# A change to a kernel

A Trainium2 kernel in Tile for eight cores. Each change is traced through the code before it is run; then its result is given, and at the end why.

## The inputs

From the reference program:

~~~python
D_MODEL = 1024
BATCH = 1
SEQ = 256
DEPTH = 2
N_RET_HEADS = 4
RET_QK_DIM = D_MODEL // N_RET_HEADS
RET_V_DIM = 2 * RET_QK_DIM
RET_QK_TOTAL = N_RET_HEADS * RET_QK_DIM
RET_V_TOTAL = N_RET_HEADS * RET_V_DIM
RET_IN_WIDTH = 2 * RET_QK_TOTAL + 2 * RET_V_TOTAL
RET_CHUNK = 128
ROPE_BASE = 10000.0
POOL_WINDOWS = (2, 4, 8, 16)
POOL_GROUPS = len(POOL_WINDOWS)
POOL_GROUP_WIDTH = D_MODEL // POOL_GROUPS
D_FF = ((8 * D_MODEL // 3 + 255) // 256) * 256
N_EXPERTS = 8
TOP_K = 2
D_FF_EXPERT = 7 * D_MODEL // 2
MOE_BLOCK = 256
N_MOD = 6
EPS = 1e-6
N_A = (DEPTH + 1) // 2
N_B = DEPTH // 2
kernel_name = 'hybrid_retention_pool_moe_adaln'
_drawn_inputs = setup_float32
def setup_float32(seed: int = 0) -> dict:
    key = jax.random.key(0)
    ks = jax.random.split(key, 24)
    f32 = jnp.float32
    nrm = lambda k, shape, s: jax.random.normal(k, shape, f32) * s
    D = D_MODEL
    return {
        'x': nrm(ks[0], (BATCH, SEQ, D), 1.0),
        'c': nrm(ks[1], (BATCH, D), 1.0),
        'ada_w': nrm(ks[2], (DEPTH, D, N_MOD * D), 0.5 * D ** -0.5),
        'ada_b': nrm(ks[3], (DEPTH, N_MOD * D), 0.01),
        'norm_gain': 1.0 + nrm(ks[4], (DEPTH, 2, D), 0.05),
        'ret_w_in': nrm(ks[5], (N_A, D, RET_IN_WIDTH), D ** -0.5),
        'ret_gn_gain': 1.0 + nrm(ks[6], (N_A, RET_V_TOTAL), 0.05),
        'ret_w_out': nrm(ks[7], (N_A, RET_V_TOTAL, D), RET_V_TOTAL ** -0.5),
        'ffn_w_gate': nrm(ks[8], (N_A, D, D_FF), D ** -0.5),
        'ffn_w_up': nrm(ks[9], (N_A, D, D_FF), D ** -0.5),
        'ffn_w_down': nrm(ks[10], (N_A, D_FF, D), D_FF ** -0.5),
        'pool_w': nrm(ks[11], (N_B, POOL_GROUPS, POOL_GROUP_WIDTH, POOL_GROUP_WIDTH), POOL_GROUP_WIDTH ** -0.5),
        'pool_b': nrm(ks[12], (N_B, POOL_GROUPS, POOL_GROUP_WIDTH), 0.01),
        'pool_scale': 1.0 + nrm(ks[13], (N_B, D), 0.1),
        'moe_router': nrm(ks[14], (N_B, D, N_EXPERTS), D ** -0.5),
        'moe_w_gate': nrm(ks[15], (N_B, N_EXPERTS, D, D_FF_EXPERT), D ** -0.5),
        'moe_w_up': nrm(ks[16], (N_B, N_EXPERTS, D, D_FF_EXPERT), D ** -0.5),
        'moe_w_down': nrm(ks[17], (N_B, N_EXPERTS, D_FF_EXPERT, D), D_FF_EXPERT ** -0.5),
        'final_norm_gain': 1.0 + nrm(ks[18], (D,), 0.05),
    }
def setup_float32(seed=0):
    import zlib
    import numpy as np
    out = dict(_drawn_inputs(seed))
    spreads = {}
    factors = {'ada_b': 3.062, 'ret_gn_gain': 5.315, 'pool_b': 23.048, 'pool_scale': 2.676}
    for name, (base, spread) in spreads.items():
        noise = np.random.default_rng([zlib.crc32(name.encode()), seed]).standard_normal(out[name].shape)
        drawn = base * np.exp(spread * noise) if base else spread * noise
        out[name] = __import__('jax').numpy.asarray(drawn.astype(out[name].dtype))
    for name, factor in factors.items():
        out[name] = (out[name] * factor).astype(out[name].dtype)
    return out
def setup_inputs():
    return {k: jnp.asarray(v).astype(jnp.bfloat16) for k, v in setup_float32(0).items()}
~~~

## The kernel

This version passes the check below.

~~~python
import numpy as np
import ml_dtypes
import concourse.bass as bass
from concourse import mybir
A8 = ("core_a", "core_b", "hbm")
BF = mybir.dt.bfloat16
F32 = mybir.dt.float32
ALU = mybir.AluOpType
ACT = mybir.ActivationFunctionType
AX = mybir.AxisListType
G8 = [list(range(8))]
EPS = 1e-6
def input_shard_spec():
    return {
        "ret_gn_gain": (None, A8),
        "ret_w_out": (None, A8, None),
        "ffn_w_gate": (None, None, A8),
        "ffn_w_up": (None, None, A8),
        "ffn_w_down": (None, A8, None),
        "pool_w": (None, ("core_a", "core_b"), None, "hbm"),
        "pool_b": (None, ("core_a", "core_b"), "hbm"),
        "pool_scale": (None, A8),
        "moe_router": (None, A8, None),
        "moe_w_gate": (None, A8, None, None),
        "moe_w_up": (None, A8, None, None),
        "moe_w_down": (None, A8, None, None),
    }
def _consts():
    bf = ml_dtypes.bfloat16
    half = 128
    inv = 10000.0 ** (-np.arange(half, dtype=np.float64) / half)
    ang = inv[:, None] * np.arange(256)[None, :]
    cs = np.concatenate([np.cos(ang), np.cos(ang), np.sin(ang), np.sin(ang)], axis=1)
    ident = np.eye(128)
    lstrict = np.triu(np.ones((128, 128)), 1)
    iota = np.tile(np.arange(128)[None, :], (128, 1))
    zsel = np.zeros((128, 240))
    for p in range(128):
        zsel[p, 112 + 4 * (p % 16)] = 1.0
    x3sel = np.zeros((128, 2, 64))
    for r in range(8):
        for a in range(16):
            x3sel[r * 16 + a, r % 2, a * 4 + r // 2] = 1.0
    x3w = np.zeros((128, 2, 192))
    x3w[:, :, 64:128] = x3sel
    qsum = np.zeros((128, 128))
    for p in range(128):
        for q in range(128):
            if p // 4 == q // 4:
                qsum[p, q] = 1.0
    shared_a = np.concatenate([ident], axis=1)
    shared_b = cs
    shared_c = np.concatenate([lstrict, iota, zsel, x3w.reshape(128, 384), qsum], axis=1)
    t = np.arange(256)
    dec = np.zeros((4, 128, 2, 256))
    band = np.zeros((4, 128, 2, 256))
    for h in range(4):
        lg = np.log1p(-(2.0 ** (-5.0 - h)))
        w = (2, 4, 8, 16)[h]
        for j in range(256):
            d = np.where(t >= j, np.exp(lg * np.maximum(t - j, 0)), 0.0) / 16.0
            dec[h, j % 128, j // 128] = d
            b = np.where((t >= j) & (t - j < w), 1.0 / np.minimum(t + 1.0, w), 0.0)
            b[j] -= 1.0
            band[h, j % 128, j // 128] = b
    oh = np.zeros((8, 128, 8))
    for k in range(8):
        oh[k, :, k] = 1.0
    f = lambda a: np.ascontiguousarray(a.astype(bf))
    return dict(a=f(shared_a), b=f(shared_b), c=f(shared_c), dec=f(dec), band=f(band),
                oh=np.ascontiguousarray(oh.astype(np.float32)))
def kernel(tc, ins, outs):
    E = mybir.EngineType
    with tc.manual_schedule(engines={E.PE, E.Activation, E.DVE, E.Pool, E.SP}):
        _kernel(tc, ins, outs)
def _kernel(tc, ins, outs):
    nc = tc.nc
    E = mybir.EngineType
    C = _consts()
    T = {k: nc.inline_tensor(v, name="cst_" + k) for k, v in C.items()}
    SYNC = mybir.DependencyInfo(mybir.DependencyClass.Sync, mybir.DependencyReason.DATA)
    with (tc.sbuf_pool(name="main", bufs=1) as P, tc.sbuf_pool(name="wts", bufs=18) as W,
          tc.psum_pool(name="ps", bufs=7) as PS):
        def blk():
            return W.tile([128, 4096], BF, tag="w8", name="w8")
        def bank(dtype=F32):
            return PS.tile([128, 512 if dtype == F32 else 1024], dtype, tag="b", name="bk")
        def mm(out, l, r, start, stop):
            nc.tensor.matmul(out, lhsT=l, rhs=r, start=start, stop=stop)
        def tl(shape, dt, name, tag=None, bufs=None):
            if tag is None:
                return P.tile(shape, dt, name=name)
            return P.tile(shape, dt, tag=tag, bufs=bufs, name=name)
        def t1(shape, dt, name):
            return tl(shape, dt, name, "t1", 10)
        def t2(shape, dt, name):
            return tl(shape, dt, name, "t2", 4)
        def th(shape, dt, name):
            return tl(shape, dt, name, "thb", 6)
        V, A, G = nc.vector, nc.scalar, nc.gpsimd
        c8 = tl([8, 128], BF, "c8")
        A.dma_start(out=c8[:], in_=ins["c"].rearrange("o (a f) -> (o a) f", a=8))
        ident = tl([128, 128], BF, "ident")
        A.dma_start(out=ident[:], in_=T["a"][:, :])
        rows = tl([128, 128], BF, "rows")
        G.dma_start(out=rows[0:96], in_=ins["ada_b"].rearrange("l (m f) -> (l m) f", f=128))
        G.dma_start(out=rows[96:128], in_=ins["norm_gain"].rearrange("l j (s f) -> (l j s) f", f=128))
        stream = []
        lim = [4 * 256]
        def sload(out, in_):
            i = nc.sync.dma_start(out=out, in_=in_)
            kb = 2 * int(np.prod(out.shape)) // 1024
            stream.append((i, kb))
            tot = 0
            for n in range(len(stream) - 1, -1, -1):
                tot += stream[n][1]
                if tot > lim[0] and n < len(stream) - 1:
                    tc.add_manual_dep(i.ins, stream[n][0].ins.name, SYNC, reason="stream depth")
                    break
            return i
        def part_(t, o, n, **kw):
            v = t[:, o:o + n]
            return v.rearrange("p (a f) -> p a f", **kw) if kw else v
        def kload(dst, src, pieces):
            n = dst.shape[1]
            st = n // pieces
            for i in range(pieces):
                sload(dst[:, i * st:(i + 1) * st], src[:, i * st:(i + 1) * st])
        adv = [ins["ada_w"][l].rearrange("(kc p) f -> p kc f", p=128) for l in range(2)]
        BX = blk()
        xf = part_(BX, 0, 2048, a=2)
        xsrc = ins["x"][0].rearrange("(c p) f -> p c f", p=128)
        kload(xf, xsrc, 2)
        pid = nc.sync.partition_id()
        hid = nc.sync.snap(pid // 2)
        B0 = blk()
        aA = part_(B0, 0, 2048, a=8)
        kload(aA, adv[0][:, :, bass.ds(pid * 256, 256)], 2)
        win = ins["ret_w_in"][0].rearrange("(kc p) f -> p kc f", p=128)
        B1 = blk()
        wq, wk = part_(B1, 0, 2048, a=8), part_(B1, 2048, 2048, a=8)
        kload(wq, win[:, :, bass.ds(hid * 256, 256)], 2)
        kload(wk, win[:, :, bass.ds(hid * 256 + 1024, 256)], 2)
        cs = part_(B0, 2048, 1024, a=4)
        sload(cs, T["b"].rearrange("p (a f) -> p a f", a=4))
        B2 = blk()
        wvg = part_(B2, 0, 4096, a=8)
        for i in range(2):
            sload(wvg[:, i * 4:i * 4 + 4, 0:256], win[:, i * 4:i * 4 + 4, bass.ds(pid * 256 + 2048, 256)])
            sload(wvg[:, i * 4:i * 4 + 4, 256:512], win[:, i * 4:i * 4 + 4, bass.ds(pid * 256 + 4096, 256)])
        dec = part_(B0, 3072, 512, a=2)
        sload(dec, T["dec"][bass.ds(hid, 1)].rearrange("o p c f -> (o p) c f"))
        xin = tl([128, 2, 128], BF, "xin")
        lim[0] = 6 * 128 + 16
        BB = blk()
        aB = part_(BB, 0, 4096, a=8)
        kload(aB, adv[0][:, :, bass.ds(pid * 512 + 2048, 512)], 8)
        B3 = blk()
        wo = part_(B3, 0, 2048, a=2)
        for i in range(4):
            sload(wo[:, i // 2, (i % 2) * 512:(i % 2) * 512 + 512], ins["ret_w_out"][0].rearrange("(c p) f -> p c f", p=128)[:, i // 2, (i % 2) * 512:(i % 2) * 512 + 512])
        sload(xin[:], xsrc[:, :, bass.ds(pid * 128, 128)])
        BC, BD = blk(), blk()
        aC = part_(BC, 0, 4096, a=8)
        kload(aC, adv[1][:, :, bass.ds(pid * 768, 512)], 8)
        aD = part_(BD, 0, 2048, a=8)
        kload(aD, adv[1][:, :, bass.ds(pid * 768 + 512, 256)], 4)
        B4, B5, B6 = blk(), blk(), blk()
        fg = part_(B4, 0, 2816, a=8)
        kload(fg, ins["ffn_w_gate"][0].rearrange("(kc p) f -> p kc f", p=128), 4)
        fu = part_(B5, 0, 2816, a=8)
        kload(fu, ins["ffn_w_up"][0].rearrange("(kc p) f -> p kc f", p=128), 4)
        fd = part_(B6, 0, 3072, a=3)
        fds = ins["ffn_w_down"][0, 0:256].rearrange("(c p) f -> p c f", p=128)
        for i in range(4):
            sload(fd[:, i // 2, (i % 2) * 512:(i % 2) * 512 + 512], fds[:, i // 2, (i % 2) * 512:(i % 2) * 512 + 512])
        sload(fd[0:96, 2], ins["ffn_w_down"][0, 256:352])
        pw = tl([128, 2, 128], BF, "pw")
        sload(pw[:], ins["pool_w"][0, 0].rearrange("(c p) f -> p c f", p=128))
        band = tl([128, 2, 256], BF, "band")
        sload(band[:], T["band"][bass.ds(hid, 1)].rearrange("o p c f -> (o p) c f"))
        rw = tl([128, 8], BF, "rw")
        sload(rw[:], ins["moe_router"][0])
        cc_ = tl([128, 1008], BF, "cc_")
        sload(cc_[:], T["c"][:, :])
        lstrict, iota = cc_[:, 0:128], cc_[:, 128:256]
        zsel, qsum = cc_[:, 256:496], cc_[:, 880:1008]
        x3w = cc_[:, 496:880].rearrange("p (h f) -> p h f", h=2)
        qsf = tl([128, 128], F32, "qsf")
        WG = ins["moe_w_gate"][0, 0].rearrange("(kc p) f -> p kc f", p=128)
        WU = ins["moe_w_up"][0, 0].rearrange("(kc p) f -> p kc f", p=128)
        WD = ins["moe_w_down"][0, 0].rearrange("(b p) f -> p b f", p=128)
        NG = 7
        moe_w = []
        def load_moe(g):
            tg, tu, td = (part_(blk(), 0, 4096, a=a) for a in (8, 8, 4))
            if g < 2:
                kload(tg, WG[:, :, g * 512:g * 512 + 512], 8)
                kload(tu, WU[:, :, g * 512:g * 512 + 512], 8)
                for b in range(4):
                    for h in range(2):
                        sload(td[:, b, h * 512:h * 512 + 512], WD[:, g * 4 + b, h * 512:h * 512 + 512])
            else:
                kload(tg, WG[:, :, g * 512:g * 512 + 512], 4)
                kload(tu, WU[:, :, g * 512:g * 512 + 512], 4)
                kload(td, WD[:, g * 4:g * 4 + 4, :], 4)
            moe_w.append((tg, tu, td))
        for g in range(2):
            load_moe(g)
        rows2 = tl([4, 128], BF, "rows2")
        G.dma_start(out=rows2[0:2], in_=ins["ret_gn_gain"].rearrange("o (b f) -> (o b) f", b=2))
        G.dma_start(out=rows2[2:3], in_=ins["pool_b"].rearrange("o g f -> (o g) f"))
        G.dma_start(out=rows2[3:4], in_=ins["pool_scale"][:, :])
        zz = tl([128, 512], BF, "zz")
        V.memset(zz[:], 0.0)
        ones = tl([128, 128], BF, "ones")
        V.memset(ones[:], 1.0)
        epst = tl([128, 1], F32, "epst")
        V.memset(epst[:], EPS)
        dmy = tl([128, 1], F32, "dmy")
        pidv = V.partition_id()
        slot0 = V.snap((pidv // 2) * 2)
        pidt = nc.tensor.partition_id()
        slotp = nc.tensor.snap((pidt // 2) * 2)
        wm = PS.tile([128, 512], F32, tag="wm", bufs=1, name="wm")
        def warm(n):
            for _ in range(n):
                mm(wm[:], zz[:, 0:128], zz[:], True, True)
        def table(f):
            A.activation(dmy[:], epst[:], f)
        def exchange(items, sems=1):
            outs_ = [it[0] for it in items]
            with tc.collective(replica_groups=G8, shared_outs=outs_, sems=sems) as cc:
                tot = [0] * sems
                dst = [[] for _ in range(sems)]
                for it in items:
                    d, s_, kind, pat = it[:4]
                    k = it[4] if len(it) > 4 else 0
                    tot[k] += cc.remote_dma_broadcast_einops(d, s_, remote_sem=cc.sems[k], **{kind: pat})
                    dst[k].append(d)
                for k in range(sems):
                    cc.wait_inc(cc.sems[k], tot[k], acquire=dst[k])
        table(ACT.Silu)
        cact = tl([8, 128], BF, "cact")
        A.activation(cact[:], c8[:], ACT.Silu)
        table(ACT.Sqrt)
        warm(5)
        tp = bank(BF)
        nc.tensor.transpose(tp[:, 0:8], cact[:], ident[0:8, 0:8])
        ccol = tl([128, 8], BF, "ccol")
        V.tensor_copy(out=ccol[:], in_=tp[:, 0:8])
        tp2 = bank(BF)
        nc.tensor.transpose(tp2[:, 0:128], rows[:], ident[:])
        cols = tl([128, 132], F32, "cols")
        V.tensor_copy(out=cols[:, 0:128], in_=tp2[:, 0:128])
        warm(3)
        mods = tl([128, 12, 8], F32, "mods")
        modf = mods[:].rearrange("p m s -> p (m s)")
        own = tl([128, 12], F32, "own")
        def mod_mm(ws, name):
            pm = bank()
            i = 0
            for w in ws:
                for b in range(w.shape[2] // 128):
                    for kc in range(8):
                        mm(pm[:, i:i + 1], w[:, kc, b * 128:b * 128 + 128], ccol[:, kc:kc + 1], kc == 0, kc == 7)
                    i += 1
            t = tl([128, i], F32, name)
            V.tensor_copy(out=t[:], in_=pm[:, 0:i])
            r = tl([128, 8, i], F32, name + "r")
            return t, r
        def mod_finish(r, c0, n):
            V.tensor_add(out=modf[:, c0:c0 + 8 * n], in0=r[:].rearrange("p r j -> p (r j)"), in1=cols[:, c0:c0 + 8 * n])
            m0, m1 = c0 // 8, c0 // 8 + n
            V.tensor_copy(out=own[:, m0:m1], in_=mods[:, m0:m1, bass.ds(pidv, 1)].rearrange("p m o -> p (m o)"))
        def acol(l, m, gi, name):
            a = tl([128, 8], F32, name)
            V.scalar_tensor_tensor(out=a[:], in0=mods[:, l * 6 + m], scalar=1.0,
                                   in1=cols[:, 96 + gi * 8:104 + gi * 8], op0=ALU.add, op1=ALU.mult)
            return a
        def pick(a, name):
            o = tl([128, 1], F32, name)
            V.tensor_copy(out=o[:], in_=a[:, bass.ds(pidv, 1)])
            return o
        ssq = tl([128, 2], F32, "ssq")
        sqx = tl([128, 2, 1024], BF, "sqx", "hn", 1)
        ssh = tl([128, 2], F32, "ssh")
        A.activation(sqx[:, 0, 0:512], xf[:, 0, 0:512], ACT.Square, accum_out=ssq[:, 0:1])
        V.scalar_tensor_tensor(out=sqx[:, 0, 512:1024], in0=xf[:, 0, 512:1024], scalar=1.0, in1=xf[:, 0, 512:1024], op0=ALU.mult, op1=ALU.mult,
                               accum_out=ssh[:, 0:1])
        A.activation(sqx[:, 1, 0:512], xf[:, 1, 0:512], ACT.Square, accum_out=ssq[:, 1:2])
        V.scalar_tensor_tensor(out=sqx[:, 1, 512:1024], in0=xf[:, 1, 512:1024], scalar=1.0, in1=xf[:, 1, 512:1024], op0=ALU.mult, op1=ALU.mult,
                               accum_out=ssh[:, 1:2])
        V.tensor_add(out=ssq[:], in0=ssq[:], in1=ssh[:])
        sdx = tl([128, 2], F32, "sdx")
        A.activation(sdx[:], ssq[:], ACT.Sqrt, bias=epst[:], scale=1.0 / 1024)
        mA, mAr = mod_mm([aA], "mA")
        exchange([(mAr[:], mA[:], "repeat", "R p f -> S p R f")])
        rsx = tl([128, 2], F32, "rsx")
        V.reciprocal(out=rsx[:], in_=sdx[:])
        for c in range(2):
            V.tensor_scalar(out=xf[:, c], in0=xf[:, c], scalar1=rsx[:, c:c + 1], scalar2=None, op0=ALU.mult)
        warm(3)
        tps = [bank(BF) for _ in range(4)]
        for c in range(2):
            for kc in range(8):
                nc.tensor.transpose(tps[kc % 4][:, (kc // 4) * 256 + c * 128:(kc // 4) * 256 + c * 128 + 128], xf[:, c, kc * 128:kc * 128 + 128], ident[:])
        mod_finish(mAr, 0, 2)
        a1 = acol(0, 1, 0, "a1")
        hn = tl([128, 8, 256], BF, "hn1", "hn", 1)
        for kc in range(8):
            src = tps[kc % 4][:, (kc // 4) * 256:(kc // 4) * 256 + 256]
            if kc % 2 == 0:
                V.tensor_scalar(out=hn[:, kc], in0=src, scalar1=a1[:, kc:kc + 1], scalar2=modf[:, kc:kc + 1], op0=ALU.mult, op1=ALU.add)
            else:
                A.activation(hn[:, kc], src, ACT.Identity, scale=a1[:, kc:kc + 1], bias=modf[:, kc:kc + 1])
        table(ACT.Silu)
        bq, bk_, bv0, bv1 = bank(), bank(), bank(), bank()
        qk = t2([128, 2, 2, 256], BF, "qk")
        m1 = t2([128, 2, 2, 256], BF, "m1")
        m2 = t2([128, 2, 2, 256], BF, "m2")
        rq = t2([128, 2, 2, 256], BF, "rq")
        for z, (bb, w) in enumerate(((bq, wq), (bk_, wk))):
            for b in range(2):
                for kc in range(8):
                    mm(bb[:, b * 256:b * 256 + 256], w[:, kc, b * 128:b * 128 + 128], hn[:, kc, :], kc == 0, kc == 7)
            A.copy(out=qk[:, z].rearrange("p a f -> p (a f)"), in_=bb[:])
            V.tensor_mul(out=m1[:, z], in0=qk[:, z], in1=cs[:, 0:2])
            V.tensor_mul(out=m2[:, z], in0=qk[:, z], in1=cs[:, 2:4])
            V.tensor_sub(out=rq[:, z, 0], in0=m1[:, z, 0], in1=m2[:, z, 1])
            V.tensor_add(out=rq[:, z, 1], in0=m2[:, z, 0], in1=m1[:, z, 1])
        vs = t1([128, 2, 256], BF, "vs")
        sg = t1([128, 2, 256], BF, "sg")
        pt = tl([128, 384], BF, "pt")
        for c, bb in enumerate((bv0, bv1)):
            for kc in range(8):
                mm(bb[:], hn[:, kc, c * 128:c * 128 + 128], wvg[:, kc, :], kc == 0, kc == 7)
            V.tensor_copy(out=vs[:, c], in_=bb[:, 0:256])
            A.activation(sg[:, c], bb[:, 256:512], ACT.Silu)
            if c == 0:
                bs = bank()
                for d in range(2):
                    mm(bs[:, 0:256], rq[:, 1, d, 0:128], rq[:, 0, d, :], d == 0, d == 1)
                for d in range(2):
                    mm(bs[:, 256:384], rq[:, 1, d, 128:256], rq[:, 0, d, 128:256], d == 0, d == 1)
                V.tensor_mul(out=pt[:, 0:256], in0=bs[:, 0:256], in1=dec[:, 0])
                V.tensor_mul(out=pt[:, 256:384], in0=bs[:, 256:384], in1=dec[:, 1, 128:256])
        bo = [bank(), bank()]
        mm(bo[0][:, 0:256], pt[:, 0:128], vs[:, 0, :], True, True)
        mm(bo[1][:, 0:256], pt[:, 128:256], vs[:, 0, :], True, False)
        mm(bo[1][:, 0:256], pt[:, 256:384], vs[:, 1, :], False, True)
        gst = tl([128, 4], F32, "gst")
        osq = t1([128, 2, 256], BF, "osq")
        for c in range(2):
            V.tensor_reduce(out=gst[:, c:c + 1], in_=bo[c][:, 0:256], axis=AX.X, op=ALU.add)
        for c in range(2):
            A.activation(osq[:, c], bo[c][:, 0:256], ACT.Square, accum_out=gst[:, 2 + c:3 + c])
        table(ACT.Sqrt)
        gsr = tl([128, 8, 4], F32, "gsr")
        mB, mBr = mod_mm([aB], "mB")
        exchange([(gsr[:], gst[:], "repeat", "R p f -> S p R f"),
                  (mBr[:], mB[:], "repeat", "R p f -> S p R f", 1)], sems=2)
        tpx = bank(BF)
        nc.tensor.transpose(tpx[:, 0:4], rows2[:], ident[0:4, 0:4])
        V.tensor_copy(out=cols[:, 128:132], in_=tpx[:, 0:4])
        tp3 = bank(BF)
        for c in range(2):
            nc.tensor.transpose(tp3[:, c * 128:c * 128 + 128], xin[:, c, :], ident[:])
        x0 = tl([128, 256], F32, "x0", "x", 3)
        V.tensor_copy(out=x0[:], in_=tp3[:, 0:256])
        warm(9)
        gsu = tl([128, 4], F32, "gsu")
        V.tensor_add(out=gsu[:], in0=gsr[:, bass.ds(slot0, 1), :].rearrange("p o f -> p (o f)"),
                     in1=gsr[:, bass.ds(slot0 + 1, 1), :].rearrange("p o f -> p (o f)"))
        gm2 = tl([128, 2], F32, "gm2")
        V.scalar_tensor_tensor(out=gm2[:], in0=gsu[:, 0:2], scalar=1.0 / 512 / 512, in1=gsu[:, 0:2], op0=ALU.mult, op1=ALU.mult)
        gva = tl([128, 2], F32, "gva")
        V.scalar_tensor_tensor(out=gva[:], in0=gsu[:, 2:4], scalar=1.0 / 512, in1=gm2[:], op0=ALU.mult, op1=ALU.subtract)
        V.tensor_scalar(out=gva[:], in0=gva[:], scalar1=0.0, scalar2=None, op0=ALU.max)
        gsd = tl([128, 2], F32, "gsd")
        A.activation(gsd[:], gva[:], ACT.Sqrt, bias=epst[:])
        grs = tl([128, 2], F32, "grs")
        V.reciprocal(out=grs[:], in_=gsd[:])
        gnb = tl([128, 2], F32, "gnb")
        V.scalar_tensor_tensor(out=gnb[:], in0=gsu[:, 0:2], scalar=-1.0 / 512, in1=grs[:], op0=ALU.mult, op1=ALU.mult)
        on = t1([128, 2, 256], BF, "on")
        yt = t1([128, 2, 256], BF, "yt")
        y = t1([128, 2, 256], BF, "y")
        A.activation(on[:, 1], bo[1][:, 0:256], ACT.Identity, scale=grs[:, 1:2], bias=gnb[:, 1:2])
        V.tensor_scalar(out=on[:, 0], in0=bo[0][:, 0:256], scalar1=grs[:, 0:1], scalar2=gnb[:, 0:1], op0=ALU.mult, op1=ALU.add)
        by_ = [bank(BF), bank(BF)]
        for c in range(2):
            V.tensor_mul(out=yt[:, c], in0=on[:, c], in1=sg[:, c])
            for b in range(2):
                nc.tensor.transpose(by_[b][:, c * 128:c * 128 + 128], yt[:, c, b * 128:b * 128 + 128], ident[:])
        V.tensor_scalar(out=y[:, 0], in0=by_[0][:, 0:256], scalar1=cols[:, 128:129], scalar2=None, op0=ALU.mult)
        A.activation(y[:, 1], by_[1][:, 0:256], ACT.Copy, scale=cols[:, 129:130])
        mod_finish(mBr, 16, 4)
        a2 = acol(0, 4, 1, "a2")
        a2o = pick(a2, "a2o")
        x0a = t1([128, 256], F32, "x0a")
        V.tensor_scalar(out=x0a[:], in0=x0[:], scalar1=a2o[:], scalar2=None, op0=ALU.mult)
        ga2 = tl([128, 1], F32, "ga2")
        V.tensor_mul(out=ga2[:], in0=own[:, 2:3], in1=a2o[:])
        ub1 = tl([128, 258], BF, "ub1")
        V.tensor_copy(out=ub1[:, 256:258], in_=own[:, 3:4].broadcast_to([128, 2]))
        def proj_rs(chunks, tag, extra=[], sems=1, mid=None):
            part = tl([128, 8, 256], BF, "pa" + tag, "part", 1)
            rec = tl([128, 8, 256], BF, "re" + tag, "rec", 1)
            n = len(chunks)
            def seg(bb, b, i0, i1):
                for i in range(i0, i1):
                    mm(bb[:, 0:256], chunks[i][0][:, b * 128:b * 128 + 128], chunks[i][1], i == 0, i == n - 1)
            pre = {}
            for b in range(4):
                pre[b] = bank()
                seg(pre[b], b, 0, n - 1)
            for b in range(8):
                bb = pre[b] if b in pre else bank()
                seg(bb, b, n - 1 if b in pre else 0, n)
                if b % 2 == 0:
                    V.tensor_copy(out=part[:, b], in_=bb[:, 0:256])
                else:
                    A.copy(out=part[:, b], in_=bb[:, 0:256])
            exchange([(rec[:], part[:], "rearrange", "R p S f -> S p R f")] + extra, sems=sems)
            if mid:
                mid()
            bb = bank()
            for r in range(8):
                mm(bb[:, 0:256], ident[:], rec[:, r, :], r == 0, r == 7)
            return bb
        FB = ((0, 128), (128, 128), (256, 96))
        mm1 = {}
        def mid_o():
            mm1["t"] = mod_mm([aC, aD], "mC")
            warm(3)
        bb = proj_rs([(wo[:, 0], y[:, 0]), (wo[:, 1], y[:, 1])], "o", mid=mid_o)
        mC, mCr = mm1["t"]
        def residual_send(bb, g, ga, xo, xa, ub, w, tag, extra=[]):
            xn = tl([128, 256], F32, "x" + tag, "x", 3)
            V.scalar_tensor_tensor(out=xn[:], in0=bb[:, 0:256], scalar=g, in1=xo[:], op0=ALU.mult, op1=ALU.add)
            V.scalar_tensor_tensor(out=ub[:, 0:256], in0=bb[:, 0:256], scalar=ga, in1=xa[:], op0=ALU.mult, op1=ALU.add)
            sq = th([128, 256], BF, "sq" + tag)
            A.activation(sq[:], xn[:], ACT.Square)
            ps = bank()
            for c in range(2):
                mm(ps[:, c:c + 1], sq[:, c * 128:c * 128 + 128], ones[:, 0:1], True, True)
            ss = tl([128, 2], F32, "ss" + tag)
            V.tensor_copy(out=ss[:], in_=ps[:, 0:2])
            ur = tl([128, 8, w], BF, "ur" + tag, "ur", 1)
            sr = tl([128, 8, 2], F32, "sr" + tag)
            exchange([(ur[:], ub[:], "repeat", "R p f -> S p R f"),
                      (sr[:], ss[:], "repeat", "R p f -> S p R f", 1)] + extra, sems=2 + len(extra))
            return xn, ur, sr
        def rstd_cols(sr, tag):
            sm = tl([128, 2], F32, "sm" + tag)
            V.tensor_reduce(out=sm[:], in_=sr[:].rearrange("p r f -> p f r"), axis=AX.X, op=ALU.add)
            sd = tl([128, 2], F32, "sd" + tag)
            A.activation(sd[:], sm[:], ACT.Sqrt, bias=epst[:], scale=1.0 / 1024)
            rs = tl([128, 2], F32, "rs" + tag)
            V.reciprocal(out=rs[:], in_=sd[:])
            return rs
        def row_bc(cols_, n, out, eng):
            bb = bank()
            for i in range(n):
                dg = th([128, 128], BF, "dg")
                V.tensor_scalar(out=dg[:], in0=ident[:], scalar1=cols_[:, i:i + 1], scalar2=None, op0=ALU.mult)
                mm(bb[:, i * 128:i * 128 + 128], ones[:], dg[:], True, True)
            eng(out=out, in_=bb[:, 0:n * 128])
        st3 = {}
        stt = tl([128, 26], F32, "stt")
        def mid_f1():
            mod_finish(mCr, 48, 6)
            a3 = acol(1, 1, 2, "a3")
            a4 = acol(1, 4, 3, "a4")
            a3o, a4o = pick(a3, "a3o"), pick(a4, "a4o")
            xa = t1([128, 256], F32, "x1a")
            V.tensor_scalar(out=xa[:], in0=x1_[0][:], scalar1=a3o[:], scalar2=None, op0=ALU.mult)
            ga = tl([128, 1], F32, "ga3")
            V.tensor_mul(out=ga[:], in0=own[:, 5:6], in1=a3o[:])
            gs = tl([128, 1], F32, "gs")
            V.tensor_mul(out=gs[:], in0=own[:, 8:9], in1=cols[:, 131:132])
            gb = tl([128, 1], F32, "gb")
            V.tensor_mul(out=gb[:], in0=gs[:], in1=cols[:, 130:131])
            rwf = tl([128, 8], F32, "rwf")
            V.tensor_scalar(out=rwf[:], in0=rw[:], scalar1=a4o[:], scalar2=None, op0=ALU.mult)
            rws = tl([128, 8], F32, "rws")
            V.tensor_copy(out=rws[:], in_=rw[:])
            identf = tl([128, 128], F32, "identf")
            V.tensor_copy(out=identf[:], in_=ident[:])
            st3.update(a4o=a4o, xa=xa, ga=ga, gb=gb, gs=gs, rwf=rwf, rws=rws, identf=identf)
        x1_ = []
        x1, ur, sr = residual_send(bb, own[:, 2:3], ga2[:], x0, x0a, ub1, 258, "1",
                                   [(mCr[:], mC[:], "repeat", "R p f -> S p R f", 2)])
        warm(3)
        x1_.append(x1)
        rs2 = rstd_cols(sr, "n2")
        rsb = t1([128, 256], F32, "rsb")
        act = tl([128, 3, 256], BF, "fact")
        fb = tl([128, 3, 2], F32, "fb")
        for b, (f0, fn) in enumerate(FB):
            bgt, but = bank(), bank()
            for kc in range(8):
                mm(bgt[0:fn, 0:257], fg[:, kc, f0:f0 + fn], ur[:, kc, 0:257], kc == 0, kc == 7)
            if b == 0:
                row_bc(rs2, 2, rsb[:], A.copy)
                table(ACT.Silu)
            V.tensor_copy(out=fb[0:fn, b, 0:1], in_=bgt[0:fn, 256:257])
            tg_ = t1([128, 256], F32, "tg_")
            V.tensor_mul(out=tg_[0:fn], in0=bgt[0:fn, 0:256], in1=rsb[0:fn])
            sl_ = t1([128, 256], F32, "sl_")
            A.activation(sl_[0:fn], tg_[0:fn], ACT.Silu, bias=fb[0:fn, b, 0:1])
            if b == 0:
                mid_f1()
            for kc in range(8):
                mm(but[0:fn, 0:257], fu[:, kc, f0:f0 + fn], ur[:, kc, 0:257], kc == 0, kc == 7)
            V.tensor_copy(out=fb[0:fn, b, 1:2], in_=but[0:fn, 256:257])
            tu_ = t1([128, 256], F32, "tu_")
            V.tensor_mul(out=tu_[0:fn], in0=but[0:fn, 0:256], in1=rsb[0:fn])
            V.scalar_tensor_tensor(out=act[0:fn, b], in0=tu_[0:fn], scalar=fb[0:fn, b, 1:2], in1=sl_[0:fn], op0=ALU.add, op1=ALU.mult)
        table(ACT.Sqrt)
        warm(1)
        def mid_f():
            warm(6)
            a4o, gs, rws = st3["a4o"], st3["gs"], st3["rws"]
            shb = th([128, 128], F32, "shb") if False else tl([128, 128], F32, "shb")
            V.tensor_copy(out=shb[:], in_=own[:, 9:10].broadcast_to([128, 128]))
            a4r = tl([128, 128], F32, "a4r")
            row_bc(a4o, 1, a4r[:], A.copy)
            gsr_ = tl([128, 128], F32, "gsr_")
            row_bc(gs, 1, gsr_[:], A.copy)
            for c in range(2):
                V.tensor_mul(out=pw[:, c], in0=pw[:, c], in1=gsr_[:])
            bsh = bank()
            mm(bsh[:, 0:8], shb[:], rws[:], True, True)
            V.tensor_copy(out=stt[:, 18:26], in_=bsh[:, 0:8])
            st3.update(a4r=a4r)
        bb = proj_rs([(fd[:, 0], act[:, 0]), (fd[:, 1], act[:, 1]), (fd[0:96, 2], act[0:96, 2])], "f", mid=mid_f)
        ub2 = tl([128, 256], BF, "ub2")
        x2, ur, sr = residual_send(bb, own[:, 5:6], st3["ga"][:], x1, st3["xa"], ub2, 256, "2")
        x2b = t1([128, 256], F32, "x2b")
        V.tensor_scalar(out=x2b[:], in0=x2[:], scalar1=st3["gb"][:], scalar2=None, op0=ALU.add)
        bxt = bank()
        for c in range(2):
            mm(bxt[:, c * 128:c * 128 + 128], x2b[:, c * 128:c * 128 + 128], st3["identf"][:], True, True)
        x2t = t1([128, 256], F32, "x2t")
        A.copy(out=x2t[:], in_=bxt[:, 0:256])
        warm(2)
        bz = [bank(), bank()]
        for c in range(2):
            for kc in range(2):
                mm(bz[c][:, 0:128], ur[:, bass.ds(slotp + kc, 1), c * 128:c * 128 + 128].rearrange("p o f -> p (o f)"),
                   pw[:, kc, :], kc == 0, kc == 1)
        rs3 = rstd_cols(sr, "n3")
        zt = th([128, 256], BF, "zt")
        V.tensor_scalar(out=zt[:, 0:128], in0=bz[0][:, 0:128], scalar1=rs3[:, 0:1], scalar2=None, op0=ALU.mult)
        A.activation(zt[:, 128:256], bz[1][:, 0:128], ACT.Copy, scale=rs3[:, 1:2])
        bf_ = bank()
        mm(bf_[:, 0:128], zt[:, 0:128], band[:, 0, 0:128], True, True)
        mm(bf_[:, 128:256], zt[:, 0:128], band[:, 0, 128:256], True, False)
        mm(bf_[:, 128:256], zt[:, 128:256], band[:, 1, 128:256], False, True)
        bt_ = bank()
        mm(bt_[:, 0:128], band[:, 0, 0:128], zt[:, 0:128], True, True)
        mm(bt_[:, 128:256], band[:, 0, 128:256], zt[:, 0:128], True, False)
        mm(bt_[:, 128:256], band[:, 1, 128:256], zt[:, 128:256], False, True)
        x3 = tl([128, 256], F32, "x3", "x", 3)
        V.tensor_add(out=x3[:], in0=bf_[:, 0:256], in1=x2b[:])
        x3t = t1([128, 2, 128], F32, "x3t")
        V.tensor_add(out=x3t[:].rearrange("p c f -> p (c f)"), in0=bt_[:, 0:256], in1=x2t[:])
        sq4 = th([128, 2, 128], BF, "sq4")
        for c in range(2):
            A.activation(sq4[:, c], x3t[:, c], ACT.Square, accum_out=stt[:, 16 + c:17 + c])
        bl = bank()
        for c in range(2):
            mm(bl[:, c * 8:c * 8 + 8], x3[:, c * 128:c * 128 + 128], st3["rwf"][:], True, True)
        utx = t1([128, 4, 128], BF, "utx")
        for c in range(2):
            V.tensor_mul(out=utx[:, c], in0=x3t[:, c], in1=st3["a4r"][:])
        V.tensor_copy(out=stt[:, 0:16], in_=bl[:, 0:16])
        V.tensor_copy(out=utx[:, 2:4], in_=x3t[:])
        str_ = tl([128, 8, 26], F32, "str_")
        h4 = tl([128, 8, 2, 128], BF, "h4", "hn", 1)
        xr = tl([128, 2, 128], BF, "xr")
        exchange([(str_[:], stt[:], "repeat", "R p f -> S p R f", 0),
                  (h4[:], utx[:, 0:2], "repeat", "R p c f -> S p R c f", 1)]
                 + [(xr[:, c], utx[:, 2 + c], "rearrange", "R (S a) f -> S (R a) f", 2) for c in range(2)], sems=3)
        lim[0] = 5 * 256
        for g in range(2, 6):
            load_moe(g)
        g2bc = tl([128, 1024], F32, "g2bc", "ur", 1)
        for hh in range(2):
            row_bc(mods[:, 11, hh * 4:hh * 4 + 4], 4, g2bc[:, hh * 512:hh * 512 + 512], A.copy)
        warm(3)
        sm = tl([128, 26], F32, "sm4")
        V.tensor_reduce(out=sm[:], in_=str_[:].rearrange("p r f -> p f r"), axis=AX.X, op=ALU.add)
        sd4 = tl([128, 2], F32, "sd4")
        A.activation(sd4[:], sm[:, 16:18], ACT.Sqrt, bias=epst[:], scale=1.0 / 1024)
        table(ACT.Silu)
        rs4 = tl([128, 2], F32, "rs4")
        V.reciprocal(out=rs4[:], in_=sd4[:])
        lg = tl([128, 2, 8], F32, "lg")
        mx = tl([128, 2, 8], F32, "mx")
        for c in range(2):
            V.scalar_tensor_tensor(out=lg[:, c], in0=sm[:, c * 8:c * 8 + 8], scalar=rs4[:, c:c + 1], in1=sm[:, 18:26],
                                   op0=ALU.mult, op1=ALU.add)
        for c in range(2):
            V.max(out=mx[:, c], in_=lg[:, c])
        le = lg[:, :, bass.ds(pidv, 1)].rearrange("p c o -> p (c o)")
        maskb = tl([128, 2], BF, "maskb")
        V.tensor_tensor(out=maskb[:], in0=le, in1=mx[:, :, 1], op=ALU.is_ge)
        bp_ = bank()
        mm(bp_[:, 0:1], lstrict, maskb[:, 0:1], True, True)
        mm(bp_[:, 1:2], lstrict, maskb[:, 1:2], True, False)
        mm(bp_[:, 1:2], ones[:], maskb[:, 0:1], False, True)
        mm(bp_[0:1, 2:3], ones[:, 0:1], maskb[:, 0:1], True, False)
        mm(bp_[0:1, 2:3], ones[:, 0:1], maskb[:, 1:2], False, True)
        posm = tl([128, 2], F32, "posm")
        big = tl([128, 2], F32, "big")
        V.tensor_scalar(out=big[:], in0=maskb[:], scalar1=-1000.0, scalar2=1000.0, op0=ALU.mult, op1=ALU.add)
        V.tensor_add(out=posm[:], in0=bp_[:, 0:2], in1=big[:])
        Gr = th([128, 2, 128], BF, "Gr")
        for c in range(2):
            V.tensor_scalar(out=Gr[:, c], in0=iota, scalar1=posm[:, c:c + 1], scalar2=rs4[:, c:c + 1],
                            op0=ALU.is_equal, op1=ALU.mult)
        warm(4)
        bh = [bank() for _ in range(4)]
        he = tl([128, 8, 128], BF, "he", "he", 1)
        for r in range(8):
            src = bh[r // 2][:, (r % 2) * 128:(r % 2) * 128 + 128]
            for c in range(2):
                mm(src, h4[:, r, c, :], Gr[:, c], c == 0, c == 1)
        for r in (0, 2, 1, 3, 4, 6, 5, 7):
            src = bh[r // 2][:, (r % 2) * 128:(r % 2) * 128 + 128]
            if (r // 2) % 2 == 0:
                V.tensor_scalar(out=he[:, r], in0=src, scalar1=mods[:, 9, r:r + 1], scalar2=None, op0=ALU.add)
            else:
                A.activation(he[:, r], src, ACT.Identity, bias=mods[:, 9, r:r + 1])
        own_n = tl([1, 2], F32, "own_n")
        V.tensor_scalar(out=own_n[:, 0:1], in0=bp_[0:1, 2:3], scalar1=128.5, scalar2=None, op0=ALU.is_ge)
        V.tensor_scalar(out=own_n[:, 1:2], in0=bp_[0:1, 2:3], scalar1=192.5, scalar2=None, op0=ALU.is_ge)
        cnt = tl([1, 1], mybir.dt.int32, "cnt")
        V.tensor_add(out=cnt[:], in0=own_n[:, 0:1], in1=own_n[:, 1:2])
        df = tl([128, 2], F32, "df")
        V.tensor_sub(out=df[:], in0=mx[:, :, 0], in1=mx[:, :, 1])
        tnh = tl([128, 2], F32, "tnh")
        A.activation(tnh[:], df[:], ACT.Tanh, scale=0.5)
        ist = tl([128, 2], F32, "ist")
        V.tensor_tensor(out=ist[:], in0=le, in1=mx[:, :, 0], op=ALU.is_ge)
        V.tensor_scalar(out=ist[:], in0=ist[:], scalar1=1.0, scalar2=-0.5, op0=ALU.mult, op1=ALU.add)
        gt = tl([128, 2], F32, "gt")
        V.tensor_mul(out=gt[:], in0=ist[:], in1=tnh[:])
        V.tensor_scalar(out=gt[:], in0=gt[:], scalar1=0.5, scalar2=None, op0=ALU.add)
        Gg = th([128, 2, 128], BF, "Gg")
        for c in range(2):
            V.tensor_scalar(out=Gg[:, c], in0=iota, scalar1=posm[:, c:c + 1], scalar2=gt[:, c:c + 1],
                            op0=ALU.is_equal, op1=ALU.mult)
        def overflow(C2):
            pos2 = tl([128, 2], F32, "pos2", "pos2", 1)
            V.tensor_scalar(out=pos2[:], in0=posm[:], scalar1=-float(128), scalar2=None, op0=ALU.add)
            G2 = th([128, 2, 128], BF, "G2")
            for c in range(2):
                V.tensor_scalar(out=G2[:, c, 0:C2], in0=iota[:, 0:C2], scalar1=pos2[:, c:c + 1], scalar2=rs4[:, c:c + 1],
                                op0=ALU.is_equal, op1=ALU.mult)
            he2 = tl([128, 8, 128], BF, "he2", "he", 1)
            for r in range(8):
                bb = bank()
                for c in range(2):
                    mm(bb[:, 0:C2], h4[:, r, c, :], G2[:, c, 0:C2], c == 0, c == 1)
                if r % 2:
                    V.tensor_scalar(out=he2[:, r, 0:C2], in0=bb[:, 0:C2], scalar1=mods[:, 9, r:r + 1], scalar2=None, op0=ALU.add)
                else:
                    A.activation(he2[:, r, 0:C2], bb[:, 0:C2], ACT.Identity, bias=mods[:, 9, r:r + 1])
            G2g = th([128, 2, 128], BF, "G2g")
            GT2 = th([128, 2, 128], BF, "GT2")
            bb = bank(BF)
            for c in range(2):
                V.tensor_scalar(out=G2g[:, c, 0:C2], in0=iota[:, 0:C2], scalar1=pos2[:, c:c + 1], scalar2=gt[:, c:c + 1],
                                op0=ALU.is_equal, op1=ALU.mult)
                nc.tensor.transpose(bb[0:C2, c * 128:c * 128 + 128], G2g[:, c, 0:C2], ident[:])
            V.tensor_copy(out=GT2[0:C2].rearrange("p c f -> p (c f)"), in_=bb[0:C2, 0:256])
            order = [1, 2, 3, 4, 5, 6, 0]
            ov_w = dict(enumerate(moe_w))
            ov_a = {}
            o0, o1 = bank(), bank()
            def down2(n):
                ac_, td_ = ov_a[order[n]], ov_w[order[n]][2]
                for b in range(4):
                    st_, sp_ = (n == 0 and b == 0), (n == NG - 1 and b == 3)
                    mm(o0[0:C2], ac_[:, b * C2:b * C2 + C2], td_[:, b, 0:512], st_, sp_)
                    mm(o1[0:C2], ac_[:, b * C2:b * C2 + C2], td_[:, b, 512:1024], st_, sp_)
            for n, g in enumerate(order):
                tg, tu, td = ov_w[g]
                bgt, but = bank(), bank()
                for bb, w in ((bgt, tg), (but, tu)):
                    for b in range(4):
                        for kc in range(8):
                            mm(bb[:, b * C2:b * C2 + C2], w[:, kc, b * 128:b * 128 + 128], he2[:, kc, 0:C2], kc == 0, kc == 7)
                sl = t2([128, 512], F32, "sl2")
                A.activation(sl[:, 0:4 * C2], bgt[:, 0:4 * C2], ACT.Silu)
                ac = tl([128, 512], BF, "ac2", "ac", 3)
                V.tensor_mul(out=ac[:, 0:4 * C2], in0=sl[:, 0:4 * C2], in1=but[:, 0:4 * C2])
                ov_a[g] = ac
                if n > 0:
                    down2(n - 1)
                if n == 1:
                    tg, tu, td = moe_w[1]
                    G.dma_start(out=tg, in_=WG[:, :, 0:512])
                    G.dma_start(out=tu, in_=WU[:, :, 0:512])
                    G.dma_start(out=td, in_=WD[:, 0:4, :])
                    ov_w[0] = (tg, tu, td)
            down2(NG - 1)
            ys2 = t2([128, 1024], BF, "ys2")
            for hh, oo in enumerate((o0, o1)):
                V.tensor_mul(out=ys2[0:C2, hh * 512:hh * 512 + 512], in0=oo[0:C2], in1=g2bc[0:C2, hh * 512:hh * 512 + 512])
            for hh in range(2):
                for c in range(2):
                    bb = bank()
                    mm(bb[:], GT2[0:C2, c], ys2[0:C2, hh * 512:hh * 512 + 512], True, True)
                    V.tensor_add(out=part[:, c, hh * 512:hh * 512 + 512], in0=part[:, c, hh * 512:hh * 512 + 512], in1=bb[:])
        by0, by1 = bank(), bank()
        acs = []
        GT = tl([128, 2, 128], BF, "GT")
        fgb = t1([128, 256], BF, "fgb")
        def down(g):
            ac, td = acs[g], moe_w[g][2]
            for b in range(4):
                st_, sp_ = (g == 0 and b == 0), (g == NG - 1 and b == 3)
                mm(by0[:], ac[:, b * 128:b * 128 + 128], td[:, b, 0:512], st_, sp_)
                mm(by1[:], ac[:, b * 128:b * 128 + 128], td[:, b, 512:1024], st_, sp_)
        for g in range(NG):
            tg, tu, td = moe_w[g]
            bgt, but = bank(), bank()
            for bb, w in ((bgt, tg), (but, tu)):
                for b in range(4):
                    for kc in range(8):
                        mm(bb[:, b * 128:b * 128 + 128], w[:, kc, b * 128:b * 128 + 128], he[:, kc], kc == 0, kc == 7)
            sl = t2([128, 512], F32, "sl")
            A.activation(sl[:], bgt[:], ACT.Silu)
            ac = tl([128, 512], BF, "ac", "ac", 3)
            V.tensor_mul(out=ac[:], in0=sl[:], in1=but[:])
            acs.append(ac)
            if g > 0:
                down(g - 1)
            if g == 0:
                load_moe(6)
            if g == 1:
                cntv = nc.values_load(cnt[0:1, 0:1], engines=[E.PE, E.Activation, E.DVE, E.Pool], min_val=0, max_val=2)
                ovd = {e: cntv for e in (E.PE, E.Activation, E.DVE, E.Pool)}
            if g == 4:
                tc.switch_hint(ovd, 3, "ovf")
            if g == 1:
                btg = bank(BF)
                for c in range(2):
                    nc.tensor.transpose(btg[:, c * 128:c * 128 + 128], Gg[:, c], ident[:])
                V.tensor_copy(out=GT[:].rearrange("p c f -> p (c f)"), in_=btg[:, 0:256])
            if g == 2:
                V.tensor_copy(out=qsf[:], in_=qsum)
                G.dma_start(out=fgb[:], in_=ins["final_norm_gain"].rearrange("(o q f) -> o q f", o=1, q=4).broadcast_to([32, 4, 256]))
        ac, td = acs[NG - 1], moe_w[NG - 1][2]
        ys = t2([128, 1024], BF, "ys")
        for hh, byh in enumerate((by0, by1)):
            for b in range(4):
                mm(byh[:], ac[:, b * 128:b * 128 + 128], td[:, b, hh * 512:hh * 512 + 512], False, b == 3)
            V.tensor_mul(out=ys[:, hh * 512:hh * 512 + 512], in0=byh[:], in1=g2bc[:, hh * 512:hh * 512 + 512])
        part = tl([128, 2, 1024], BF, "partm", "part", 1)
        rec = tl([128, 2, 1024], BF, "recm", "rec", 1)
        srec = []
        for hh in range(2):
            for c in range(2):
                srec.append((rec[:, c, hh * 512:hh * 512 + 512], part[:, c, hh * 512:hh * 512 + 512], "rearrange", "R (S a) f -> S (R a) f", hh))
                bb = bank()
                mm(bb[:], GT[:, c], ys[:, hh * 512:hh * 512 + 512], True, True)
                if c == 0:
                    A.copy(out=part[:, c, hh * 512:hh * 512 + 512], in_=bb[:])
                else:
                    V.tensor_copy(out=part[:, c, hh * 512:hh * 512 + 512], in_=bb[:])
        for arm in tc.Switch(ovd, 3, "ovf"):
            if arm:
                overflow(64 * arm)
        exchange(srec, sems=2)
        table(ACT.Sqrt)
        bx = bank()
        mm(bx[:, 0:256], zz[:, 0:128], zz[:, 0:256], True, False)
        for c in range(2):
            for hf in range(2):
                o = 64 - c * 64
                mm(bx[:, hf * 128:hf * 128 + 128], x3w[:, hf, o:o + 128], xr[:, c, :], False, False)
        warm(4)
        for q in range(4):
            for c in range(2):
                o = 112 - (c * 64 + q)
                mm(bx[:, 0:256], zsel[:, o:o + 128], rec[:, c, q * 256:q * 256 + 256], False, c == 1 and q == 3)
        fr = tl([128, 8, 256], BF, "fr", "ur", 1)
        def final_norm(xsrc_):
            fsq = t1([128, 256], F32, "fsq")
            fss = tl([128, 1], F32, "fss", "fss", 1)
            A.activation(fsq[:], xsrc_, ACT.Square, accum_out=fss[:])
            bf2 = bank()
            mm(bf2[:, 0:1], qsf[:], fss[:], True, True)
            fsd = tl([128, 1], F32, "fsd", "fsd", 1)
            A.activation(fsd[:], bf2[:, 0:1], ACT.Sqrt, bias=epst[:], scale=1.0 / 1024)
            frs = tl([128, 1], F32, "frs", "frs", 1)
            V.reciprocal(out=frs[:], in_=fsd[:])
            fo = th([128, 256], BF, "fo")
            V.scalar_tensor_tensor(out=fo[:], in0=xsrc_, scalar=frs[:], in1=fgb[:], op0=ALU.mult, op1=ALU.mult)
            exchange([(fr[:], fo[:], "repeat", "R p f -> S p R f")])
        final_norm(bx[:, 0:256])
        ov = outs[0][0].rearrange("(c r a) (q f) -> c (a q) r f", c=2, r=8, q=4)
        for c in range(2):
            eng = nc.sync if c == 0 else nc.scalar
            eng.dma_start(out=ov[c], in_=fr[c * 64:c * 64 + 64])
~~~

## The check

Each version is built for the chip and then run in the instruction-level simulator with its race detector on. The run must end, and the outputs must be finite and agree with the reference within bounds. A version can fail by a data race, a semaphore race, a deadlock, NaN or inf, wrong values, a read of memory that it has not written, or a refusal by the build. The simulator fills memory that was never written with NaN and refuses most reads of bytes that still belong to an earlier tile. Tile gives a tile its slot at its first write; tiles of one tag take their slots in the order in which the code first writes them, while other ready work may be reordered; a deadlock over slots is found when the kernel is built.

## Change 1, to the kernel above

~~~diff
--- before.py
+++ after.py
@@ -80,7 +80,7 @@
     T = {k: nc.inline_tensor(v, name="cst_" + k) for k, v in C.items()}
     SYNC = mybir.DependencyInfo(mybir.DependencyClass.Sync, mybir.DependencyReason.DATA)
     with (tc.sbuf_pool(name="main", bufs=1) as P, tc.sbuf_pool(name="wts", bufs=18) as W,
-          tc.psum_pool(name="ps", bufs=7) as PS):
+          tc.psum_pool(name="ps", bufs=5) as PS):
         def blk():
             return W.tile([128, 4096], BF, tag="w8", name="w8")
         def bank(dtype=F32):
@@ -681,7 +681,7 @@
             order = [1, 2, 3, 4, 5, 6, 0]
             ov_w = dict(enumerate(moe_w))
             ov_a = {}
-            o0, o1 = bank(), bank()
+            o0, o1 = by0, by1
             def down2(n):
                 ac_, td_ = ov_a[order[n]], ov_w[order[n]][2]
                 for b in range(4):
@@ -717,8 +717,8 @@
                     bb = bank()
                     mm(bb[:], GT2[0:C2, c], ys2[0:C2, hh * 512:hh * 512 + 512], True, True)
                     V.tensor_add(out=part[:, c, hh * 512:hh * 512 + 512], in0=part[:, c, hh * 512:hh * 512 + 512], in1=bb[:])
-        by0, by1 = bank(), bank()
-        acs = []
+        by0, by1 = (PS.tile([128, 512], F32, tag=n, bufs=1, name=n) for n in ("by0", "by1"))
+        acs = {}
         GT = tl([128, 2, 128], BF, "GT")
         fgb = t1([128, 256], BF, "fgb")
         def down(g):
@@ -727,7 +727,7 @@
                 st_, sp_ = (g == 0 and b == 0), (g == NG - 1 and b == 3)
                 mm(by0[:], ac[:, b * 128:b * 128 + 128], td[:, b, 0:512], st_, sp_)
                 mm(by1[:], ac[:, b * 128:b * 128 + 128], td[:, b, 512:1024], st_, sp_)
-        for g in range(NG):
+        def gate_up(g):
             tg, tu, td = moe_w[g]
             bgt, but = bank(), bank()
             for bb, w in ((bgt, tg), (but, tu)):
@@ -738,7 +738,9 @@
             A.activation(sl[:], bgt[:], ACT.Silu)
             ac = tl([128, 512], BF, "ac", "ac", 3)
             V.tensor_mul(out=ac[:], in0=sl[:], in1=but[:])
-            acs.append(ac)
+            acs[g] = ac
+        for g in range(NG - 1):
+            gate_up(g)
             if g > 0:
                 down(g - 1)
             if g == 0:
@@ -756,27 +758,31 @@
             if g == 2:
                 V.tensor_copy(out=qsf[:], in_=qsum)
                 G.dma_start(out=fgb[:], in_=ins["final_norm_gain"].rearrange("(o q f) -> o q f", o=1, q=4).broadcast_to([32, 4, 256]))
-        ac, td = acs[NG - 1], moe_w[NG - 1][2]
-        ys = t2([128, 1024], BF, "ys")
-        for hh, byh in enumerate((by0, by1)):
-            for b in range(4):
-                mm(byh[:], ac[:, b * 128:b * 128 + 128], td[:, b, hh * 512:hh * 512 + 512], False, b == 3)
-            V.tensor_mul(out=ys[:, hh * 512:hh * 512 + 512], in0=byh[:], in1=g2bc[:, hh * 512:hh * 512 + 512])
         part = tl([128, 2, 1024], BF, "partm", "part", 1)
         rec = tl([128, 2, 1024], BF, "recm", "rec", 1)
-        srec = []
-        for hh in range(2):
-            for c in range(2):
-                srec.append((rec[:, c, hh * 512:hh * 512 + 512], part[:, c, hh * 512:hh * 512 + 512], "rearrange", "R (S a) f -> S (R a) f", hh))
-                bb = bank()
-                mm(bb[:], GT[:, c], ys[:, hh * 512:hh * 512 + 512], True, True)
-                if c == 0:
-                    A.copy(out=part[:, c, hh * 512:hh * 512 + 512], in_=bb[:])
-                else:
-                    V.tensor_copy(out=part[:, c, hh * 512:hh * 512 + 512], in_=bb[:])
+        def last_group():
+            gate_up(NG - 1)
+            down(NG - 2)
+            ac, td = acs[NG - 1], moe_w[NG - 1][2]
+            ys = t2([128, 1024], BF, "ys")
+            for hh, byh in enumerate((by0, by1)):
+                for b in range(4):
+                    mm(byh[:], ac[:, b * 128:b * 128 + 128], td[:, b, hh * 512:hh * 512 + 512], False, b == 3)
+                V.tensor_mul(out=ys[:, hh * 512:hh * 512 + 512], in0=byh[:], in1=g2bc[:, hh * 512:hh * 512 + 512])
+            for hh in range(2):
+                for c in range(2):
+                    bb = bank()
+                    mm(bb[:], GT[:, c], ys[:, hh * 512:hh * 512 + 512], True, True)
+                    if c == 0:
+                        A.copy(out=part[:, c, hh * 512:hh * 512 + 512], in_=bb[:])
+                    else:
+                        V.tensor_copy(out=part[:, c, hh * 512:hh * 512 + 512], in_=bb[:])
         for arm in tc.Switch(ovd, 3, "ovf"):
+            last_group()
             if arm:
                 overflow(64 * arm)
+        srec = [(rec[:, c, hh * 512:hh * 512 + 512], part[:, c, hh * 512:hh * 512 + 512], "rearrange", "R (S a) f -> S (R a) f", hh)
+                for hh in range(2) for c in range(2)]
         exchange(srec, sems=2)
         table(ACT.Sqrt)
         bx = bank()
~~~

### Trace

**Step 1. The diff, hunk by hunk.**
- Hunk 1: `tc.psum_pool(name="ps", bufs=5)`, was 7; tag `b` has 5 banks.
- Hunk 2: in `overflow`, `o0, o1 = by0, by1` replaces two `bank()` tiles.
- Hunk 3: `by0`, `by1` get tags of their own, `bufs=1`; `acs` becomes a dict.
- Hunk 4: the group body becomes `gate_up(g)`.
- Hunk 5: `acs[g] = ac`; the outer loop covers g = 0..5.
- Hunk 6: `part` and `rec` are named earlier; group 6, `down(5)`, the last down, `ys` and the four `part` copies move into `last_group()`, which every arm of `tc.Switch(ovd, 3, "ovf")` calls; `srec` is built after the arms.

**Step 2. PSUM total.** Tag `b` takes 5 banks, `wm` 1, `by0` 1, `by1` 1: 8 banks of 2 KiB, which is the 8 the Trainium skill's PSUM page gives. It fits exactly.

**Step 3. Does any place hold more than 5 tiles of tag `b`?** Program order is the measure, since `tc.manual_schedule` names all five engines.
- The four `tps` are read by the `hn` writes before `bq` is first written. At most 4 are live.
- First writes then run `bq`, `bk_`, `bv0`, `bs`, `bv1`. `bq` and `bk_` are each copied in their own trip, so the peak is small.
- `bo[0]`, `bo[1]` live with `pm` of `mB`, `tpx`, `tp3`: 5, and each of the last three is copied out at once. `bo` is read before `by_` is first written.
- `proj_rs` writes `pre[0..3]`, and at b = 4 a fifth bank follows the copy of `pre[0]`. Both `y` reads precede it. Peak 4.
- FFN: `bgt`, the `row_bc` bank and `but` are three; trip 1 begins after their readers.
- Pool part: `bxt`, two `bz`, `bf_`, `bt_`; `bxt` is copied before `bz`.
- Router: `bp_` lives to `own_n`, and `bh` adds four. That is exactly 5, and no other tile is live, for `bl` was read into `stt`. It fits with nothing over.
- Group loop: `bgt`, `but`, `btg`: 3.

The smaller pool closes without a cycle.

**Step 4. The accumulation in `by0`, `by1`.** `down(0)` starts both with `st_` true; `down(1)` to `down(4)` run outside the arms, at g = 2..5. Inside an arm `down(5)` continues with both flags false, since `sp_` needs g = 6. Then the last four matmuls per half run with start false and `b == 3` as stop. `V.tensor_mul(out=ys...)` reads the result. In `overflow`, `down2(0)` starts again with `st_` true at n = 0, b = 0, after that read in program order; Tile tracks the WAR on the tile. The values are those of the old order. `o0[0:C2]` with C2 = 64 or 128 writes a subset of the bank's partitions, and only those are read. This part holds.

**Step 5. Names and moved reads.** `overflow` reads `part`, `by0`, `by1` from the enclosing scope at call time; all are bound by then. `part` is written by `last_group` in whichever arm executes, before `overflow` adds to it and before `exchange(srec, sems=2)`. `acs[6]` is rebound in each arm before its use. `srec` lists hh outer, c inner, as before. `GT` and `g2bc` are written before the Switch.

**Step 6. Tag `ac`, `bufs=3`.** At the Switch `acs[3]` and `acs[4]` have had their last reads, `down(3)` and `down(4)`. `acs[5]` is read in `down(NG - 2)` of arm 0, arm 1 and arm 2. In arm 1, `ac2` needs only two live slots (n and n-1, as `down2(n - 1)` follows the write of n). If `acs[5]` keeps one of three until arm 2, two remain. From a free pool that suffices, though with no spare.

**Step 7. Which other tiles are now read in every arm?** `gate_up(6)` reads `he`: `mm(bb[...], w[...], he[:, kc], ...)`. The allocation is `he = tl([128, 8, 128], BF, "he", "he", 1)`, a tag with one slot. `overflow` makes `he2 = tl([128, 8, 128], BF, "he2", "he", 1)`, the same tag and the same single slot. Before the change the last read of `he` was group 6 outside the Switch, so the slot was free on entering arm 1.

Now the code writes, in order:
- arm 0: `last_group()` reads `he`;
- arm 1: `last_group()` reads `he`, then `overflow(64)` first-writes `he2`;
- arm 2: `last_group()` reads `he` again, then `overflow(128)` first-writes its own `he2`.

The `he2` of arm 1 needs the slot of `he`. A tile's release depends on all its accessors, and one group of them, 64 matmuls per projection pair in arm 2, comes after that write. In arm 1 the first trip of `for r in range(8)` at r = 0 runs `A.activation(he2[:, 0, 0:C2], ...)`, which must wait for a release that stands later, in arm 2 or after the Switch. Arm 2 cannot be reached before arm 1 has been scheduled. The wait is circular.

**Step 8. Could something break that cycle?** At run time only one arm executes, so in arm 1 `he` is dead after its own `gate_up(6)`. A release made separately in each arm would make the slot free. No printed line makes such a release: `he` is one tile allocated outside the Switch, and its accessors lie in three arms. How the builder treats a tile of an outer scope in sibling arms is not printed. A second slot would also break it, but both lines say `1`. If the slot were handed over regardless, the cycle would be broken too; no printed line shows that.

**Step 9. Remaining places.** Tag `t2` has 4 slots: `sl` and `ys`, then `sl2` and `ys2`, all opened and closed within one arm. `part` of tag `part` follows a holder whose last read is the exchange in `proj_rs`. Weight blocks get no new tile inside the arms; the reload in `overflow` writes into `moe_w[1]`, which `last_group` does not read (it reads groups 5 and 6). Operands keep their engines and memories: matmul reads SBUF and writes PSUM, `V.tensor_mul` has one PSUM input, and no Pool instruction touches PSUM.

**Step 10. Weighing.** The PSUM split, the accumulation and the new names hold. The one-slot tag `he` does not on the printed lines: `he` stays live into arm 2 while arm 1 asks for its slot. That is a deadlock over slots, to be found when the kernel is built, on every schedule. Ranked after it is the tight `ac` tag. The forecast is a deadlock at `he2` in arm 1; the remaining doubt is a release made arm by arm.

Verdict before the run: it deadlocks (chance of passing: 27 in 100).

### Result

The version deadlocked.

~~~text
concourse.bass_interp.DeadlockException: Deadlock detected!
Tile he2_1867 (needed by I-1871, InstActivation from kernel.py::672) is waiting for a slot of tag 'he' of pool 'main' (bufs=1); all of that tag's slots are held by he_1084.
Tile bk_1888 (needed by I-1889, InstMatmult from kernel.py::89) is waiting for a slot of tag 'b' of pool 'ps' (bufs=5); all of that tag's slots are held by bk_1868, bk_1872, bk_1876, bk_1880, bk_1884.
If the tiles on a line above must be live at the same time, raise bufs= for their tag or give some of them another tag.
Core 0, ins I-1879, InstActivation from kernel.py::672 deadlocked waiting for instruction I-1871, InstActivation from kernel.py::672 to start in instruction I-1879
Core 0, ins I-1883, InstTensorScalarPtr from kernel.py::670 deadlocked waiting for instruction I-1875, InstTensorScalarPtr from kernel.py::670 to start in instruction I-1883
Core 0, ins I-1887, InstActivation from kernel.py::672 deadlocked waiting for instruction I-1879, InstActivation from kernel.py::672 to start in instruction I-1887
Core 0, ins I-1890, InstMatmult from kernel.py::89 deadlocked waiting for instruction I-1889, InstMatmult from kernel.py::89 to start in instruction I-1890
Core 0, ins I-1891, InstTensorScalarPtr from kernel.py::670 deadlocked waiting for instruction I-1890, InstMatmult from kernel.py::89 to complete in instruction I-1891
Core 0, ins I-1891, InstTensorScalarPtr from kernel.py::670 deadlocked waiting for instruction I-1883, InstTensorScalarPtr from kernel.py::670 to start in instruction I-1891
Core 0, ins I-1893, InstMatmult from kernel.py::89 deadlocked waiting for instruction I-1889, InstMatmult from kernel.py::89 to start in instruction I-1893
Core 0, ins I-1894, InstMatmult from kernel.py::89 deadlocked waiting for instruct
~~~

## Trying a fix

Step 7 found this fault: he_1084 is `he`, he2_1867 is arm 1's `he2`, and I-1871 its r = 0 write. The bank line follows from it: five `bb` (bk_1868 to bk_1884) await those writes. This repair supplies a slot without adding SBUF; `t2` slots already hold 2048 bytes.

~~~diff
--- before.py
+++ after.py
@@ -662,5 +662,5 @@
                 V.tensor_scalar(out=G2[:, c, 0:C2], in0=iota[:, 0:C2], scalar1=pos2[:, c:c + 1], scalar2=rs4[:, c:c + 1],
                                 op0=ALU.is_equal, op1=ALU.mult)
-            he2 = tl([128, 8, 128], BF, "he2", "he", 1)
+            he2 = t2([128, 8, 128], BF, "he2")
             for r in range(8):
                 bb = bank()
~~~

`he2` no longer asks for the slot of `he`. It shares tag `t2`, 4 slots of 2048 bytes, with `sl`, `ys`, `sl2` and `ys2`, whose readers all stand earlier or in the same arm; one slot for `he2` leaves three. The SBUF total is unchanged. Tag `ac` is tight: `acs[5]` may stay held, leaving two slots for `ac2`, which suffice. A hidden fault in the arms is the remaining risk, judged small. Chance of passing: 85 in 100.

The patched version passed the check.

The run confirms that moving `he2` to tag `t2` removes the wait, and that `t2` with 4 slots and `ac` with 3 suffice as the code stands; the patched version was not run on a chip. The patch cures the fault for the check and keeps `last_group()` in every arm. It gives up one `t2` slot while `he2` lives, which leaves three for `sl2` and `ys2`.

## Why change 1 failed

The rule is the builder's: a tile's release depends on all its accessors, those in later arms included, and a new tile of the tag needs the slot at its first write. That the first arm with an overflow is the one that stops is likely; the message names no arm. In the kernel before the change, group 6 ran outside the Switch, so the last read of `he` came before any arm.

On a chip. The build stops while the instructions are being ordered, so no program exists and nothing reaches a chip.

The trace in hindsight. The forecast was right, and step 7 decided it. Recounting gives 8 PSUM banks, 5 live around `bp_` and `bh`, and 64 matmuls per `gate_up`.

Step 8's doubt about a release made arm by arm is settled: the slot was still held. Its fallback, a slot "handed over regardless", did not occur. Step 6's view of tag `ac` is borne out: the patched version leaves that tag at three slots and passes. The five banks in the message are a consequence of `he2`, not a miscount in step 3.

To carry over. When reads of an outer tile move into the arms of a Switch, look in each arm for a new tile of the same tag, and check whether the slots suffice while the outer tile stays held.
